# A change to a kernel

A Trainium2 kernel in raw Bass. Each change is traced through the code before it is run; then its result is given, and at the end why.

## The inputs

From the reference program:

~~~python
D_MODEL = 1024
BATCH = 1
SEQ = 128
DEPTH = 2
DEC_BATCH = 1
DEC_SEQ = 128
PAST_LEN = 128
GRID_W = 64
HEAD_DIM = 64
ROPE_THETA = 10000.0
ROPE_FREQS = HEAD_DIM // 4
Q_BLOCK = 128
RMS_EPS = 1e-6
N_EVEN = (DEPTH + 1) // 2
N_ODD = DEPTH // 2
A_Q_HEADS = 8
A_KV_HEADS = 2
A_GROUP = A_Q_HEADS // A_KV_HEADS
B_HEADS = 4
B_V_DIM = 2 * HEAD_DIM
A_Q_W = A_Q_HEADS * HEAD_DIM
A_KV_W = A_KV_HEADS * HEAD_DIM
B_QK_W = B_HEADS * 2 * HEAD_DIM
B_V_W = B_HEADS * B_V_DIM
AB_IN = A_Q_W + 2 * A_KV_W + 2 * B_QK_W + B_V_W
AB_OUT = A_Q_W + B_V_W
AB_SPLITS = (A_Q_W, A_Q_W + A_KV_W, A_Q_W + 2 * A_KV_W, A_Q_W + 2 * A_KV_W + B_QK_W,
             A_Q_W + 2 * A_KV_W + 2 * B_QK_W)
C_HEADS = 16
C_WIDTH = C_HEADS * HEAD_DIM
NA_ROWS = 8
NA_COLS = 16
N_EXPERTS = 16
N_GROUPS = 4
EXPERTS_PER_GROUP = N_EXPERTS // N_GROUPS
TOP_K = 2
D_EXPERT = 1024
kernel_name = 'hybrid_diffusion_prefix_step'
F32 = jnp.float32
~~~

The reference program's inputs, by name, type and shape:

~~~text
x_prompt: float32 [1, 128, 1024]
x_sample: float32 [1, 128, 1024]
cache_a_k: float32 [1, 1, 128, 2, 64]
cache_a_v: float32 [1, 1, 128, 2, 64]
cache_b_k: float32 [1, 1, 128, 4, 2, 64]
cache_b_v: float32 [1, 1, 128, 4, 128]
cache_c_k: float32 [1, 1, 128, 16, 64]
cache_c_v: float32 [1, 1, 128, 16, 64]
c: float32 [1, 1024]
c_ctx: float32 [1024]
w_mod: float32 [2, 1024, 6144]
b_mod: float32 [2, 6144]
norm_mix: float32 [2, 1024]
norm_ffn: float32 [2, 1024]
w_in_ab: float32 [1, 1024, 2304]
w_out_ab: float32 [1, 1024, 1024]
a_q_norm: float32 [1, 64]
a_k_norm: float32 [1, 64]
b_q_norm: float32 [1, 64]
b_k_norm: float32 [1, 64]
lam_q1: float32 [1, 64]
lam_k1: float32 [1, 64]
lam_q2: float32 [1, 64]
lam_k2: float32 [1, 64]
b_subln: float32 [1, 128]
w_in_c: float32 [1, 1024, 3072]
w_out_c: float32 [1, 1024, 1024]
c_q_norm: float32 [1, 64]
c_k_norm: float32 [1, 64]
c_rpb: float32 [1, 16, 15, 31]
w_router: float32 [1024, 16]
b_router: float32 [16]
w_gate: float32 [2, 16, 1024, 1024]
w_up: float32 [2, 16, 1024, 1024]
w_down: float32 [2, 16, 1024, 1024]
~~~

## The kernel

This version passes the check below. Parts that the changes do not touch are left out, as marked.

~~~python
import numpy as np
import concourse.bass as bass
from concourse import mybir
from contextlib import ExitStack
F32 = mybir.dt.float32
I32 = mybir.dt.int32
ALU = mybir.AluOpType
ACT = mybir.ActivationFunctionType
AX = mybir.AxisListType
D = 1024
P = 128
DC = D // P
TT = 2
# ... lines 14 to 25 left out
UC = 512
SLOTS = 6
CAP = 64
ROUNDS_MAX = TT * P // CAP
PAIRS = NE // 2
MOE_UNITS = 12
GC = 4 * UC
AHEAD = 4
OUTSIDE = AHEAD + 7
SHIFT = 3
LAST_PIECES = [(6, 0, 2), (6, 2, 4), (8, 0, 2), (8, 2, 4), (10, 0, 2), (10, 2, 3), (10, 3, 4)]
CONST = {}
_at = 0
for _name, _n in (("ident", P), ("mhalf", HD),
                  ("upper", P), ("ones", P), ("iota", CAP), ("iota1", CAP), ("selg", 8),
                  ("neg", P), ("low4", 16), ("cos", HD), ("ssin", HD), ("thr", ROUNDS_MAX - 1),
                  ("before", ROUNDS_MAX * NE)):
    CONST[_name] = (_at, _n)
    _at += _n
NCONST = _at
NFIRST = CONST["upper"][0]
def constants():
    c = np.zeros((P, NCONST), np.float32)
    def block(name):
        at, n = CONST[name]
        return c[:, at:at + n]
    row, lane = np.arange(P)[:, None], np.arange(P)[None, :]
    block("ident")[:] = row == lane
    block("upper")[:] = row < lane
    block("ones")[:] = 1.0
    block("iota")[:] = np.arange(CAP)[None, :]
    block("iota1")[:] = 1.0 + np.arange(CAP)[None, :]
    for j in range(4):
        for t in range(TT):
            block("selg")[:, 2 * j + t] = (np.arange(P) == 32 * j + t) | (np.arange(P) == 32 * j + 2)
    block("mhalf")[:] = -0.5
    col = np.arange(P) % GRID_W
    first = np.clip(col - NA_COLS // 2, 0, GRID_W - NA_COLS)
    inside = (col[None, :] >= first[:, None]) & (col[None, :] < first[:, None] + NA_COLS)
    block("neg")[:] = np.where(inside, 0.0, MASKED)
    block("low4")[:] = (np.arange(4)[None, :] < np.arange(4)[:, None]).reshape(1, 16)
    freq = 10000.0 ** (-np.arange(16, dtype=np.float32) / np.float32(16))
    for half, pos in enumerate((np.arange(P) // GRID_W, np.arange(P) % GRID_W)):
        angle = pos.astype(np.float32)[:, None] * freq.astype(np.float32)[None, :]
        for part, sign in ((0, -1.0), (1, 1.0)):
            at = half * 32 + part * 16
            block("cos")[:, at:at + 16] = np.cos(angle)
            block("ssin")[:, at:at + 16] = sign * np.sin(angle)
    block("before")[:] = -1.0 - CAP * np.repeat(np.arange(ROUNDS_MAX), NE)[None, :]
    block("thr")[:] = CAP * np.arange(1, ROUNDS_MAX)[None, :]
    return c
NORMED = {0: [(0, 8, 0), (512, 2, 1), (768, 8, 2), (1280, 8, 3)], 1: [(0, 16, 4), (1024, 16, 5)]}
SPANS = {0: [(0, 640), (768, 1792)], 1: [(0, 2048)]}
SQUARED = {0: 1792, 1: 2048}
ROPED = [(0, 10), (768, 16)]
QKV_COLS = {0: AB_IN, 1: 3 * C_W}
IN_UNITS = {l: -(-QKV_COLS[l] // UC) for l in QKV_COLS}
Q_CHUNKS = {0: [0, 768], 1: [0, 512]}
O_COLS = {0: [0, 768], 1: [0, 512]}
K_JOBS = {(0, 0): 2, (0, 1): 3, (1, 0): 2, (1, 1): 4}
BATCHES = 4
TURNS = 2 * BATCHES
ORDER = {0: (2, 3, 0, 1), 1: (0, 1, 2, 3)}
def turn(l, j):
    return (1 if j < BATCHES else 0), ORDER[l][j % BATCHES]
FILL = {
    0: {"front": [("in", 0, 1), ("hT", 0, 0), ("in", 1, 1), ("in", 2, 1), ("in", 3, 1)],
        "head": [("mod", 0, 1, 0), ("in", 4, 1), ("mod", 0, 1, 1), ("in", 0, 0), ("mod", 0, 1, 2), ("in", 1, 0)],
        "keys": [("mod", 0, 1, 3), ("in", 2, 0)],
        "scores": [("mod", 0, 2, 0), ("in", 3, 0), ("mod", 0, 2, 1)],
        0: [("in", 4, 0), ("modT", 1)],
        1: [("T", 0), ("mod", 0, 2, 2), ("mod", 0, 2, 3)],
        2: [("modT", 2), ("mod", 1, 0, 0), ("mod", 1, 0, 1)],
        3: [("mod", 1, 0, 2), ("oT", 1), ("mod", 1, 0, 3)],
        4: [("wo", 0, 1), ("nextT", 0)],
        5: [("wo", 1, 1)],
        (6,): [("mod", 1, 1, 0)],
        6: [("oT", 0)],
        (7,): [("mod", 1, 1, 1)],
        7: [("hT", 1, 1), ("wo", 0, 0), ("rt", 1), ("hk", 1), ("woh", 0), ("woh", 1), ("rc",), ("xT",), ("mod", 1, 1, 2),
            ("rt", 0), ("hT", 1, 0), ("mod", 1, 1, 3), ("hk", 0), ("pos",), ("nextT", 1)]},
# ... lines 107 to 117 stand in the diff
        (7,): [("modT", 2)],
        7: [("hT", 1, 1), ("wo", 0, 0), ("hk", 1), ("woh", 0), ("woh", 1), ("rt", 1), ("xT",),
            ("rt", 0), ("hT", 1, 0), ("hk", 0), ("pos",)]}}
def banks_of(l, item):
    kind, rest = item[0], item[1:]
    if kind == "mod":
        return []
    if kind == "in":
        return [("qkv", l) + rest]
    if kind == "nextT":
        return [("modT", 1) + rest]
    if kind == "T":
        return [("T", l, rest[0], i) for i in range(2 + K_JOBS[l, rest[0]])]
    if kind == "hT":
        return [("hT", l) + rest + (h,) for h in range(2)]
    if kind == "xT":
        return [("xT", l, h) for h in range(2)]
    if kind == "hk":
        return [("hk", l, rest[0], h) for h in range(2)]
    if kind == "rt":
        return [("rt", l, rest[0])]
    if kind == "pos":
        return [("pos", l), ("count", l)]
    return [(kind, l) + rest]
def dense_units(l):
    inputs, out = [("in", l, u) for u in range(IN_UNITS[l])], [("out", l, u) for u in range(2)]
    mods = lambda l, g: [("mod", l, g, k) for k in range(4)]
    if l == 0:
        return mods(0, 0) + inputs + mods(0, 1) + mods(0, 2) + mods(1, 0) + out + mods(1, 1)
    scales = mods(1, 2)
    return inputs + scales[0:2] + out + scales[2:4]
def points(l):
    return ["front", "head", "keys", "scores"] + [p for j in range(TURNS) for p in ((j,), j)]
def released(l):
    order = [("mod", 0, 0, k) for k in range(4)] if l == 0 else []
    for point in points(l):
        for item in FILL[l].get(point, []):
            if item[0] == "mod":
                order.append(item)
            elif item == ("woh", 1):
                order.append(("out", l, 1))
            elif item[0] in ("in", "wo") and item[2] == 0:
                order.append(("in" if item[0] == "in" else "out", l, item[1]))
    return order
EMPTIED_BY = {"vecT": "dve", "bT": "dve", "modT": "dve", "T": "act", "S": "act", "PT": "act",
              "O": "dve", "oT": "act", "wo": "dve", "woh": "dve", "hk": "act", "rc": "dve", "pos": "dve", "count": "dve"}
APART = ("in", 0, 4)
def ring_units(l):
    return [u for u in dense_units(l) if u != APART]
def pt_jobs(l, t, b):
    return 2 if t == 1 and (l == 1 or b < 2) else 1
def squared_cols(l, u):
    return max(0, min(UC, SQUARED[l] - u * UC))
def psum_jobs():
    names = [("vecT",), ("bT",)]
    for l in range(LAYERS):
        def add(*items):
            for item in items:
                names.extend(banks_of(l, item))
        add(("hT", 0, 1))
        if l == 0:
            add(("modT", 0))
        add(*FILL[l]["front"])
        add(*FILL[l]["head"])
        add(("T", 1))
        add(*FILL[l]["keys"])
        for j in range(2):
            add(*[("S",) + turn(l, j) + (e,) for e in range(2)])
        add(*FILL[l]["scores"])
        for j in range(TURNS):
            t, b = turn(l, j)
            add(*[("PT", t, b, k) for k in range(pt_jobs(l, t, b))])
            if j + 2 < TURNS:
                add(*[("S",) + turn(l, j + 2) + (e,) for e in range(2)])
            add(*FILL[l].get((j,), []))
            add(("O", t, b))
            add(*FILL[l].get(j, []))
        names.append(None)
    def engine(name):
        kind = name[0]
# ... lines 198 to 203 left out
        if kind == "qkv":
# ... lines 205 to 208 left out
def build(nc, a):
    ctx = ExitStack()
    with ctx:
# ... lines 212 to 269 left out
        qkv = [work[:, 3072 * t:3072 * (t + 1)] for t in range(TT)]
# ... lines 271 to 376 left out
        scored, heads = [("S", 0) + turn(0, 3) + (e,) for e in range(2)], [("T", 0, 0, i) for i in range(2 + K_JOBS[0, 0])]
# ... lines 378 to 387 left out
        mods_used = {u: i + 1 for i, u in enumerate(u for l in range(LAYERS) for u in released(l) if u[0] == "mod")}
# ... lines 389 to 402 left out
        projected = [("qkv", l, u, t) for l in range(LAYERS)
                     for name, _ in jobs if name[0:2] == ("qkv", l) for u, t in [name[2:]] if squared_cols(l, u)]
# ... lines 405 to 422 left out
        def read_at(unit):
            if unit[0] == "mod":
# ... lines 425 to 427 left out
            return filled, fill(("qkv", l, u, 0) if kind == "in" else ("woh", l, 1) if u else ("wo", l, 0, 0))
        def emptied_by(name):
            return emptied[engine_of[name]], done_at[name]
# ... lines 431 to 450 left out
        def _(sp):
            def load(g):
                u, slot = units[g], dense_slot(g)
                if u[0] == "mod":
# ... lines 455 to 459 left out
            def experts(l):
# ... lines 461 to 547 left out
                sp.wait_ge(*emptied_by(("wo", l, 1, 1)))
# ... lines 549 to 556 left out
                for k in range(free, SLOTS):
                    load_first(k)
                    if free_order[l][k - SLOTS] == ("out", l, 0):
# ... lines 560 to 564 left out
                        sp.wait_ge(*emptied_by(("woh", l, 1)))
# ... lines 566 to 579 left out
                for n in (1, 2):
                    for k in range(2 * l if n == 1 else 0, MOE_UNITS):
                        if (n, k) == (1, SLOTS):
                            load_where_kept()
                        elif ring_turn(n, k) is None:
# ... lines 585 to 633 left out
        def _(pool):
# ... lines 635 to 644 left out
            pool.wait_ge(filled, fill(("qkv", 0, 1, 1)))
# ... lines 646 to 664 left out
            def spread_gates(l):
# ... lines 666 to 668 left out
                if l == 1:
                    pool.wait_ge(x_ready, 8)
                    pool.wait_ge(filled, fill(("S", 1) + turn(1, BATCHES - 1) + (1,)))
# ... lines 672 to 675 left out
            for l in range(LAYERS):
                if l == 1:
                    power("norm", 1, 0, 1)
                    power("norm", 1, 0, 0)
                    pool.wait_ge(filled, fill(("qkv", 1, 0, 1)))
# ... lines 681 to 684 left out
                    pool.wait_ge(filled, fill(("qkv", 1, 1, 1)))
# ... lines 686 to 695 left out
                pool.wait_ge(*emptied_by(("qkv", l, IN_UNITS[l] - 1, 0)))
# ... lines 697 to 700 left out
                for name, at, n in outs:
                    pool.dma_start(a[name], qkv[0][:, at:at + n]).then_inc(out_kv[l], 16)
# ... lines 703 to 712 left out
        def _(pe):
            order = iter(range(len(jobs)))
            def bank_free(name):
                k = number[name]
                assert k == next(order), name
                if k >= 7 and k not in after_loop:
                    pe.wait_ge(*emptied_by(jobs[k - 7][0]))
# ... lines 720 to 730 left out
            def mod(l, group, k):
                halves = (l, group, k) == (0, 0, 3)
                w = rows2[3 if halves else arrived(("mod", l, group, k))]
# ... lines 734 to 770 left out
            def project(l, u, t):
                if ("in", l, u) == APART:
                    pe.wait_ge(gbuf_unit_loaded, 16)
                    w = in_gbuf
                else:
                    w = ring[arrived(("in", l, u))]
                n = unit_cols(("in", l, u))
                b = bank_free(("qkv", l, u, t))
                first = (u, t) == (0, 1)
                for h in range(2):
                    if not first:
                        pe.wait_ge(*emptied_by(("hT", l, 0, t, h)))
                for i in range(DC):
                    c = 4 * ((i + 1) % 2) + i // 2
                    if first and i < 6:
                        pe.wait_ge(chunk_ready[("dve", "act")[i % 2]], 3 * l + i // 2 + 1)
                    elif first:
                        pe.wait_ge(*emptied_by(("hT", l, 0, t, (i + 1) % 2)))
                    ins = pe.matmul(b[:, 0:n], hT[:, c, t * P:(t + 1) * P], w[:, c, 0:n], start=i == 0, stop=i == DC - 1)
                ins.then_inc(filled, 1)
            def out_project(l, u, t):
                w = ring[arrived(("out", l, u))]
                b = bank_free(("wo", l, u, t))
                pe.wait_ge(*emptied_by(("O", l, t, ORDER[l][-1])))
                if l == 0:
                    pe.wait_ge(*emptied_by(("oT", 0, t)))
                for c in range(DC):
                    ins = pe.matmul(b[:, :], oT(l, t, c), w[:, c, :], start=c == 0, stop=c == DC - 1)
                ins.then_inc(filled, 1)
            def last_out(l, half):
                w, n = ring[arrived(("out", l, 1))], UC // 2
                b = bank_free(("woh", l, half))
                for c in range(DC):
                    ins = pe.matmul(b[:, 0:n], oT(l, 0, c), w[:, c, half * n:(half + 1) * n], start=c == 0, stop=c == DC - 1)
                ins.then_inc(filled, 1)
            def outputs_transposed(l, t):
                pe.wait_ge(o_ready, 2 - t)
                transposes(("oT", l, t), [qkv[t][:, 768 + i * P:768 + (i + 1) * P] for i in range(4)])
            def heads_transposed(l, t):
                pe.wait_ge(normed, 2 * l + 2 - t)
                if t == 1:
                    pe.wait_ge(ld_cache[l], 16 * (4 if l == 0 else 2))
                X = qkv[t]
                chunk = lambda base, at: base[:, at:at + P]
                parts = [[chunk(X, at + i * P) for i in range(4)] for at in Q_CHUNKS[l]]
                if l == 0:
                    parts += [([chunk(cache, 0)] if t else []) + [chunk(X, 512)], [chunk(X, 1280 + i * P) for i in range(4)]]
                    if t:
                        parts += [[chunk(cache, 256 + i * P) for i in range(4)]]
                else:
                    parts += [[chunk(X, 1024 + (4 * h + i) * P) for i in range(4)] for h in range(2)]
                    if t:
                        parts += [[chunk(cache, (4 * h + i) * P) for i in range(4)] for h in range(2)]
                for i, p in enumerate(parts):
                    transposes(("T", l, t, i), p)
            def scores(l, j):
                t, b = turn(l, j)
                if j % BATCHES == 0:
                    for i in range(2 + K_JOBS[l, t]):
                        pe.wait_ge(*emptied_by(("T", l, t, i)))
                nk = P * (1 + t)
                banks = [bank_free(("S", l, t, b, e)) for e in range(2)]
                for i in range(2):
                    for e in range(2):
                        h = 4 * b + 2 * i + e
                        kc = h // 2 if l == 1 else (h // 4 if h < 8 else 2 + (h - 8) // 2)
                        rows = slice(64 * e, 64 * e + 64)
                        ins = pe.matmul(banks[e][:, i * nk:(i + 1) * nk], QT[rows, h // 2, :], KT[rows, kc, 0:nk],
                                        start=True, stop=True, tile_position=(64 * e, 0))
                        if i == 1:
                            ins.then_inc(filled, 1)
            def probs_transposed(l, j):
                t, b = turn(l, j)
                pe.wait_ge(shared, l * TURNS + j + 1)
                heads = range(2) if l == 0 and b >= 2 else range(4)
                chunks = [(kc, h) for kc in range(1 + t) for h in heads]
                per = len(chunks) // pt_jobs(l, t, b)
                for k in range(pt_jobs(l, t, b)):
                    transposes(("PT", l, t, b, k), [PR[:, j % 2, h, kc * P:(kc + 1) * P] for kc, h in chunks[k * per:(k + 1) * per]])
            def values(l, j):
                t, b = turn(l, j)
                X, pt = qkv[t], PTs[:, j % 2]
                ob = bank_free(("O", l, t, b))
                for k in range(pt_jobs(l, t, b)):
                    pe.wait_ge(*emptied_by(("PT", l, t, b, k)))
                if j % BATCHES == 0:
                    pe.wait_ge(*emptied_by(("qkv", l, IN_UNITS[l] - 1, t)))
                def keys(kc, own, kept, width):
                    return cache[:, kept:kept + width] if kc < t else X[:, own:own + width]
                if l == 0 and b >= 2:
                    for h in range(2):
                        at = P * (2 * (b - 2) + h)
                        for kc in range(1 + t):
                            ins = pe.matmul(ob[:, h * P:(h + 1) * P], pt[:, 2 * kc + h, :], keys(kc, 1792 + at, 768 + at, P),
                                            start=kc == 0, stop=kc == t)
                elif l == 0:
                    for kc in range(1 + t):
                        for e in range(2):
                            ins = pe.matmul(ob[64 * e:64 * e + 64, 0:2 * P], keys(kc, 640 + HD * b, 128 + HD * b, HD),
                                            pt[:, 4 * kc + 2 * e:4 * kc + 2 * e + 2, :], start=kc == 0, stop=kc == t,
                                            tile_position=(0, 64 * e))
                else:
                    for i in range(2):
                        for kc in range(1 + t):
                            for e in range(2):
                                at = HD * (4 * b + 2 * i + e)
                                ins = pe.matmul(ob[64 * e:64 * e + 64, i * P:(i + 1) * P], keys(kc, 2 * C_W + at, C_W + at, HD),
                                                pt[:, 4 * kc + 2 * e + i, :], start=kc == 0, stop=kc == t,
                                                tile_position=(0, 64 * e))
                ins.then_inc(filled, 1)
            def logits(l, t):
                if t == 0:
                    pe.wait_ge(router_scaled, l + 1)
                pe.wait_ge(ld_router, 32)
                b = bank_free(("rt", l, t))
                for c in range(DC):
                    if c % 4 == 0:
                        pe.wait_ge(*emptied_by(("hT", l, 1, 1, c // 4) if t else ("xT", l, c // 4)))
                    ins = pe.matmul(b[:, 0:NE], hT[:, c, t * P:(t + 1) * P], (wr if t else wr0)[:, c, :], start=c == 0, stop=c == DC - 1)
                ins.then_inc(filled, 1)
                if (l, t) == (1, 0):
                    keep_busy(2)
            def token_rows(l, t):
                for h in range(2):
                    if (l, t, h) == (1, 0, 1):
                        keep_busy(4)
                    pe.wait_ge(*emptied_by(("hT", l, 1, t, h)))
                    transposes(("hk", l, t, h), [hT[:, 4 * h + i, t * P:(t + 1) * P] for i in range(4)])
            def shift_logits(l):
                pe.wait_ge(*emptied_by(("modT", l, 1)))
                pe.wait_ge(ld_router, 32)
                b = bank_free(("rc", 0)) if l == 0 else sums_bank
                for c in range(DC):
                    ins = pe.matmul(b[:, 0:NE], modc[:, l, 2, 0, c:c + 1].to_broadcast([P, P]), wr[:, c, :], start=c == 0, stop=c == DC - 1)
                ins.then_inc(filled if l == 0 else shift_ready, 1)
            def rows_transposed(l):
                pe.wait_ge(x_ready, 8 * l + 4)
                for h in range(2):
                    transposes(("xT", l, h), [channels(x[:, 0, :], 4 * h + i) for i in range(4)])
                if l == 1:
                    pe.wait_ge(mod_emptied, 6)
                    keep_busy(2)
            def positions(l):
                pe.wait_ge(ld_const, 16)
                pe.wait_ge(mask_ready, l + 1)
                b = bank_free(("pos", l))
                pe.matmul(b[:, 0:16], K("upper"), chosen[:, 0, :], start=True, stop=True)
                pe.matmul(b[:, 16:32], K("upper"), chosen[:, 1, :], start=True, stop=False)
                pe.matmul(b[:, 16:32], K("ones"), chosen[:, 0, :], start=False, stop=True).then_inc(filled, 1)
                b = bank_free(("count", l))
                pe.matmul(b[:, 0:16], K("ones"), chosen[:, 0, :], start=True, stop=False)
                pe.matmul(b[:, 0:16], K("ones"), chosen[:, 1, :], start=False, stop=True).then_inc(filled, 1)
            def meanwhile(l, point):
                job = {"in": project, "modT": mod_transposed, "wo": out_project, "rt": logits, "hk": token_rows,
                       "oT": outputs_transposed, "hT": norm, "T": heads_transposed, "pos": positions, "woh": last_out}
                for item in FILL[l].get(point, []):
                    if item[0] == "mod":
                        mod(*item[1:])
                    elif item[0] == "nextT":
                        mod_transposed(1, item[1])
                    elif item[0] in ("rc", "xT"):
                        {"rc": shift_logits, "xT": rows_transposed}[item[0]](l)
                    else:
                        job[item[0]](l, *item[1:])
            def attention(l):
                meanwhile(l, "head")
                heads_transposed(l, 1)
                meanwhile(l, "keys")
                scores(l, 0)
                scores(l, 1)
                meanwhile(l, "scores")
                for j in range(TURNS):
                    probs_transposed(l, j)
                    if j + 2 < TURNS:
                        scores(l, j + 2)
# ... lines 946 to 948 left out
            def experts(l):
# ... lines 950 to 971 left out
                def product(n, k, banks, lhs, ready, half_done=None):
# ... lines 973 to 977 left out
                    for e in range(2):
                        if apart[e]:
                            pe.wait_ge(m["kept_loaded1" if n else f"kept_loaded{e}"], 16 * (KEPT_LOADS[1, l] + KEPT_AGAIN if n else KEPT_LOADS[e, l]))
                        elif slots[e] is None:
# ... lines 982 to 1055 left out
                pe.wait_ge(*emptied_by(before[0]))
                for t in range(TT):
                    for h in range(2):
                        pe.wait_ge(*emptied_by(("hk", l, t, h)))
# ... lines 1060 to 1065 left out
                def pair(n, final=False):
# ... lines 1067 to 1073 left out
                    if isinstance(n, int) and n == 0:
                        for name in behind:
                            pe.wait_ge(*emptied_by(name))
                        gather(0, (1,))
                    elif not final:
# ... lines 1079 to 1123 left out
            for k in range(4):
                mod(0, 0, k)
# ... lines 1126 to 1134 left out
        def _(act):
# ... lines 1136 to 1141 left out
            def mod(l, group):
# ... lines 1143 to 1188 left out
            def project(l, u, t):
                name, n, m = ("qkv", l, u, t), unit_cols(("in", l, u)), squared_cols(l, u)
                b = bank_of(name)
                act.wait_ge(filled, fill(name))
                ins = act.activation(qkv[t][:, u * UC:u * UC + n], b[:, 0:n], ACT.Copy)
# ... lines 1194 to 1199 left out
            def heads_transposed(l, t):
                own = P * t
                for i in range(2 + K_JOBS[l, t]):
                    name = ("T", l, t, i)
# ... lines 1204 to 1207 left out
                    elif l == 1:
                        at = 0 if i >= 4 else own
                        dst = KT[:, 4 * (i % 2):4 * (i % 2) + 4, at:at + P]
                    elif i == 2:
# ... lines 1212 to 1247 left out
            def meanwhile(l, point):
                for item in FILL[l].get(point, []):
                    if item[0] == "in" and engine_of[("qkv", l) + item[1:]] == "act" or item[0] == "in" and squared_cols(l, item[1]):
                        project(l, *item[1:])
                    elif item[0] == "mod" and item[3] == 3:
                        mod(*item[1:3])
                    elif item[0] in ("oT", "hT") or item[0] == "T" and l == 1:
                        {"oT": outputs_transposed, "hT": modulate, "T": heads_transposed}[item[0]](l, *item[1:])
            def attention(l):
# ... lines 1257 to 1261 left out
                meanwhile(l, "scores")
# ... lines 1263 to 1323 left out
            act.wait_ge(*emptied_by(("vecT",)))
            act.activation(sig[:, :], vT[:, 0:16], ACT.Sigmoid).then_inc(sig_ready, 1)
            for l in range(LAYERS):
                norm(l, 0, 1)
                if l == 0:
                    mod(0, 0)
# ... lines 1330 to 1346 left out
                if l == 0:
                    mod(1, 1)
# ... lines 1349 to 1351 left out
        def _(dve):
# ... lines 1353 to 1362 left out
            def mod(l, group):
# ... lines 1364 to 1383 left out
                if group != 1:
                    dve.wait_ge(*emptied_by(name))
# ... lines 1386 to 1424 left out
            def largest_logit(l, t):
                name = ("rt", l, t)
                dve.wait_ge(filled, fill(name))
                if t == 0:
                    dve.wait_ge(*(emptied_by(("rc", 0)) if l == 0 else (shift_taken, 1)))
                    dve.scalar_tensor_tensor(out=lg[:, :], in0=bank_of(name)[:, 0:NE], scalar=ss[:, 0:1], in1=rc[:, :],
                                             op0=ALU.mult, op1=ALU.add).then_inc(emptied["dve"], 1)
                    dve.wait_ge(*emptied_by(name))
                then(dve.tensor_reduce(st2[:, t:t + 1], bank_of(name)[:, 0:NE] if t else lg[:, :], AX.X, ALU.max))
                dve.tensor_scalar(st2[:, t:t + 1], st2[:, t:t + 1], -1.0, None, ALU.mult).then_inc(logit_max, 1)
            def project(l, u, t):
                name, n, m = ("qkv", l, u, t), unit_cols(("in", l, u)), squared_cols(l, u)
# ... lines 1437 to 1441 left out
                elif t == 1:
                    dve.wait_ge(filled, fill(name))
                    dve.tensor_copy(qkv[1][:, u * UC:u * UC + n], bank_of(name)[:, 0:n]).then_inc(emptied["dve"], 1)
            def heads_of(t, lo, n):
                return qkv[t][:, lo:lo + n * HD].rearrange("p (h d) -> p h d", d=HD)
            def qk_asked(l, t):
                dve.wait_ge(*emptied_by(("qkv", l, 3, t)))
# ... lines 1449 to 1463 left out
            def rotate():
                dve.wait_ge(ld_const, 16)
                ssin = K("ssin").rearrange("p (a b f) -> p a b f", a=2, b=2)
                for lo, n in ROPED:
                    v, w = (z[:, lo:lo + n * HD].rearrange("p (h a b f) -> p h a b f", a=2, b=2, f=16) for z in (qkv[1], rot))
# ... lines 1469 to 1476 left out
                for lo, n in ROPED:
                    cols = slice(lo, lo + n * HD)
                    ins = dve.tensor_tensor(qkv[1][:, cols], qkv[1][:, cols], rot[:, cols], ALU.add)
# ... lines 1480 to 1485 left out
            def maxima(l, j):
                t, b = turn(l, j)
                nk = P * (1 + t)
                if j >= 2:
                    dve.wait_ge(*emptied_by(("S", l) + turn(l, j - 2) + (1,)))
# ... lines 1491 to 1506 left out
            def shares(l, j):
                t, b = turn(l, j)
                nk, s, r = P * (1 + t), j % 2, rinv[:, j % 2, :]
                dve.wait_ge(*emptied_by(("S", l, t, b, 1)))
# ... lines 1511 to 1523 left out
            def outputs(l, j):
# ... lines 1525 to 1528 left out
                dst = qkv[t][:, at:at + 256] if l == 0 and b >= 2 else oT(l, t, 2 * b, 2)
                dve.tensor_copy(dst, bank_of(name)[:, 0:256]).then_inc(emptied["dve"], 1)
            def sub_asked(t):
                v = qkv[t][:, 768:1280].rearrange("p (h d) -> p h d", h=4)
                w = qkv[t][:, 0:512].rearrange("p (h d) -> p h d", h=4)
                dve.wait_ge(*emptied_by(("O", 0, t, 3)))
# ... lines 1535 to 1537 left out
            def sub_norm(t):
                v = qkv[t][:, 768:1280].rearrange("p (h d) -> p h d", h=4)
# ... lines 1540 to 1542 left out
            def out_project(l, u, t):
# ... lines 1544 to 1547 left out
                dve.wait_ge(*emptied_by(name))
                dve.tensor_tensor(x[:, t, cols], x[:, t, cols], tmp[:, k % 2, :], ALU.add).then_inc(x_ready, 1)
            def last_out(l):
                n = UC // 2
                for half in range(2):
# ... lines 1553 to 1555 left out
                    dve.wait_ge(*emptied_by(name))
                    ins = dve.tensor_tensor(x[:, 0, cols], x[:, 0, cols], tmp[:, 1, half * n:(half + 1) * n], ALU.add)
                ins.then_inc(x_ready, 1)
            def meanwhile(l, point):
                for item in FILL[l].get(point, []):
                    if item[0] in ("in", "modT", "wo", "hT"):
                        {"in": project, "modT": mod, "wo": out_project, "hT": modulate}[item[0]](l, *item[1:])
                    elif item[0] == "nextT":
                        mod(1, item[1])
            def attention(l):
# ... lines 1566 to 1572 left out
                meanwhile(l, "scores")
# ... lines 1574 to 1604 left out
            def router(l):
                flat = lambda v: v[:, :, :].rearrange("p t e -> p (t e)")
                per_token = lambda v: v.unsqueeze(2).to_broadcast([P, TT, NE])
                for t in (1, 0):
                    dve.wait_ge(*(emptied_by(("rt", l, 1)) if t else (prompt_scored, l + 1)))
# ... lines 1610 to 1636 left out
                dve.wait_ge(*emptied_by(name))
            def slots(l):
# ... lines 1639 to 1643 left out
                dve.wait_ge(*emptied_by(name))
                for t in range(TT):
                    ins = dve.tensor_tensor(table(slot_t, t), by_rounds(slot_of[:, t, :]), K("before").rearrange("p (r e) -> p r e", e=NE), ALU.add)
# ... lines 1647 to 1652 left out
            def experts(l):
# ... lines 1654 to 1674 left out
                def hidden(n, h):
# ... lines 1676 to 1679 left out
                    elif isinstance(n, int) and n == 0:
# ... lines 1681 to 1731 left out
                if l == 0:
                    mod(1, 1)
# ... lines 1734 to 1769 left out
            for l in range(LAYERS):
                if l == 0:
                    norm_asked(0, 0, 1)
                    normed_rows(0, 0, 1)
                    mod(0, 0)
# ... lines 1775 to 1829 left out
~~~

## The check

Each version is built for the chip and then run in the instruction-level simulator with its race detector on. The run must end, and the outputs must be finite and agree with the reference within bounds. A version can fail by a data race, a semaphore race, a deadlock, NaN or inf, wrong values, a read of memory that it has not written, or a refusal by the build. The simulator fills memory that was never written with NaN and refuses most reads of bytes that still belong to an earlier tile.

## Change 1, to the kernel above

~~~diff
--- before.py
+++ after.py
@@ -107,11 +107,11 @@
     1: {"front": [("in", 0, 1), ("hT", 0, 0), ("in", 1, 1), ("in", 2, 1), ("in", 3, 1)],
         "head": [("in", 0, 0), ("in", 1, 0)],
         "keys": [("in", 2, 0), ("in", 3, 0)],
-        "scores": [("in", 4, 1), ("in", 5, 1)],
-        0: [("in", 4, 0)],
-        1: [("T", 0), ("mod", 1, 2, 0), ("in", 5, 0)],
-        2: [("mod", 1, 2, 1)],
-        3: [("mod", 1, 2, 2)],
+        "scores": [("in", 4, 1), ("in", 4, 0)],
+        0: [("mod", 1, 2, 0), ("in", 5, 1)],
+        1: [("T", 0), ("mod", 1, 2, 1), ("in", 5, 0)],
+        2: [("mod", 1, 2, 2)],
+        3: [],
         4: [("wo", 0, 1)],
         5: [("wo", 1, 1)],
         (6,): [("mod", 1, 2, 3)],
~~~

### Trace

1. The diff has one hunk, in `FILL[1]`.
 - "scores": `("in", 5, 1)` leaves and `("in", 4, 0)` comes in from point 0.
 - Point 0: now `("mod", 1, 2, 0), ("in", 5, 1)`.
 - Point 1: `("T", 0)`, then `("mod", 1, 2, 1)` in place of `("mod", 1, 2, 0)`, then `("in", 5, 0)`.
 - Point 2: `("mod", 1, 2, 2)` in place of `("mod", 1, 2, 1)`.
 - Point 3: now empty.
 Touched: the job numbering of `psum_jobs`, the `filled` and `emptied` counts, the order given by `released(1)`, and V columns 2048 to 3071 of `qkv[0]` and `qkv[1]`.

2. Who reads the moved units? `QKV_COLS[1]` is 3*C_W = 3072, so `IN_UNITS[1]` is 6. Unit 4 fills columns 2048..2559 and unit 5 fills 2560..3071. Both are V columns, read by `values` through `2 * C_W + at`, with `at = HD * (4 * b + 2 * i + e)`. Batches 0 and 1 read unit 4, and batches 2 and 3 read unit 5.

3. Where does point 0 stand relative to `values(1, 0)`? `psum_jobs` adds, for each j: the PT banks, the S banks of j + 2, `FILL[l].get((j,), [])`, then `("O", t, b)`, then `FILL[l].get(j, [])`. The key here is the integer 0, so its items follow O. The PE's own lines after `scores(l, j + 2)` are left out, but each job calls `bank_free`, whose `assert k == next(order), name` makes the PE issue jobs in that list's order. Projection (1,5,1) is therefore issued after `values(1, 0)`.

4. Run j = 0. `turn(1, 0)` is t = 1, b = ORDER[1][0] = 0. `values` has `if j % BATCHES == 0: pe.wait_ge(*emptied_by(("qkv", l, IN_UNITS[l] - 1, t)))`. With j = 0 that is `emptied_by(("qkv", 1, 5, 1))`. The data that b = 0 needs is only columns 2048..2303, in unit 4, yet the wait names unit 5.

5. Can that wait be met? The bank of ("qkv",1,5,1) is emptied by ACT or DVE; the lines that choose which are left out. DVE's visible branch does `dve.wait_ge(filled, fill(name))` before the `tensor_copy` that increments, and ACT's `project` does `act.wait_ge(filled, fill(name))` before its activation. The increment on `filled` comes from `ins.then_inc(filled, 1)` at the end of the PE's `project(1, 5, 1)`, which by step 3 stands behind `values(1, 0)` in the PE's stream. The wait needs the emptier, the emptier needs the projection, and the projection stands behind the wait.

6. Could the count be reached by other increments? `emptied_by` returns `done_at[name]`, the count that stands for this job on its engine. If DVE is the emptier, the job also follows ("O",1,1,0), whose fill is the last matmul of the stuck `values`. If ACT is the emptier, it cannot pass its `filled` wait to supply later increments. The Trainium skill's architecture overview says that each engine has its own instruction stream and that the engines synchronize only through semaphores, so nothing else releases the PE.

7. The earlier placement made the wait satisfiable: "scores" came before the loop, so unit 5 for t = 1 was projected ahead of O at j = 0. The second user of this wait, j = 4 with t = 0, names ("qkv",1,5,0), projected at point 1. That one still precedes its reader.

8. Does unit 4 stay in order? (4,1) and (4,0) are both projected in "scores", before any `values`. For t = 0, `project` waits on `("hT", 1, 0, 0, h)`, placed in "front". That place closes.

9. Does the ring order stay feasible? `released(1)` now runs in 0..4, mod 0, mod 1, in 5, mod 2, and onward, where before it was in 4, mod 0, in 5, mod 1. `dense_units(1)` loads inputs 0..5, then mods 0 and 1, then out 0 and 1, then mods 2 and 3. With SLOTS = 6, mods 0 and 1 need early releases, and inputs 0 and 1 supply them in "head". The loader lines that turn this order into waits are mostly left out, and no conflict shows in the printed ones.

10. Ranking: the cycle of steps 3 to 5 holds on every schedule, because it lies in one in-order PE program and its semaphore chain. It is met at layer 1, turn 0, before any output of that layer's experts. No printed build assertion is broken, since the job list and the PE calls both follow `FILL`. The forecast is a deadlock, with the PE stopped in `values(1, 0)`.

Verdict before the run: it deadlocks (chance of passing: 3 in 100).

### Result

The version deadlocked.

~~~text
DeadlockException: Deadlock detected!
simulate(): machine quiescent with 49 timeline(s) still parked — deadlock:
  core 0 I-1116: parked on SemWait { wait: SyncWait { sync_type: semaphore, id: 185, ant_name: Some("qk_normed"), wait_mode: sem_ge_imm, wait_value: Some(4), wait_reg: None }, receive_overhead_ns: 8 }
  core 0 I-2969: parked on SemWait { wait: SyncWait { sync_type: semaphore, id: 102, ant_name: Some("bank_emptied_dve"), wait_mode: sem_ge_imm, wait_value: Some(50), wait_reg: None }, receive_overhead_ns: 29 }
  core 0 I-4684: parked on SemWait { wait: SyncWait { sync_type: semaphore, id: 100, ant_name: Some("bank_filled"), wait_mode: sem_ge_imm, wait_value: Some(117), wait_reg: None }, receive_overhead_ns: 8 }
[cut]
~~~

## Trying a fix

Steps 4 and 5 found it. I-2969, on bank_emptied_dve at 50, is likely the PE in `values(1, 0)`; I-4684, on bank_filled at 117, likely an emptier. The repair returns only `("in", 5, 1)` to "scores", ahead of the wait; every other move stays.

~~~diff
--- before.py
+++ after.py
@@ -108,6 +108,6 @@
         "head": [("in", 0, 0), ("in", 1, 0)],
         "keys": [("in", 2, 0), ("in", 3, 0)],
-        "scores": [("in", 4, 1), ("in", 4, 0)],
-        0: [("mod", 1, 2, 0), ("in", 5, 1)],
+        "scores": [("in", 4, 1), ("in", 5, 1), ("in", 4, 0)],
+        0: [("mod", 1, 2, 0)],
         1: [("T", 0), ("mod", 1, 2, 1), ("in", 5, 0)],
         2: [("mod", 1, 2, 2)],
~~~

Projection (1,5,1) now precedes `values(1, 0)`, so its emptier can meet the wait. The release order of the change is untouched. Three projections now stand in "scores", so the banks of S for turn 2 reuse those of S for turn 1, seven jobs back. Those need emptying before the PE goes on, which should happen without turn 2. The left-out loader and softmax lines keep some risk. Chance of passing: 83 in 100.

The patched version passed the check.

The patched version passed, which bears out the cycle through unit 5; it was not run on a chip. The patch cures the fault by putting the producer back ahead of its wait. It gives up one move of the change, the late projection of (1,5,1), and keeps the earlier (4,0) and the shifted `mod` items. The forecast kept some risk for the left-out loader and softmax lines, and the check showed no fault there.

## Why change 1 failed

The rule is that a wait must not stand ahead, in one in-order stream, of the job whose completion it needs. It comes from the code's own order and semaphores, with one instruction stream per engine (the Trainium skill's overview), so a chip would hang too (not run). Before the change these lines were safe because unit 5 for t = 1 was projected before the loop.

The trace in hindsight. Steps 3 to 5 decided it. The result points to DVE as the emptier left open in step 5, since a parked wait is on `bank_emptied_dve`, but the message does not name the engine that waits, and the cycle holds with either emptier. Step 6's argument for DVE then applies. Step 3 inferred the PE's order from `bank_free`, as the attention lines after `scores(l, j + 2)` are left out; the deadlock and the pass of the patched version, which moves only `("in", 5, 1)`, agree with it. Step 9 rested on left-out loader lines; the patched version keeps the changed release order and passes in the simulator.

To carry over. When a producer job is moved later in an engine's program, find every wait on that same engine that needs it, directly or through another engine's work, including waits that name a later unit than the data needs, and check that the job is still issued before them.
